# A change to a kernel

A Trainium2 kernel in Tile. Each change is traced through the code before it is run; then its result is given, and at the end why.

## The reference

~~~python
import jax
import jax.numpy as jnp
from jax import lax
import numpy as np
D_MODEL = 2048
BATCH = 1
SEQ = 512
DEPTH = 1
GRID_W = 64
N_MIXERS = 2
N_NA_LAYERS = (DEPTH + N_MIXERS - 1) // N_MIXERS
N_MLA_LAYERS = DEPTH // N_MIXERS
RMS_EPS = 1e-6
NA_HEADS = 16
NA_HEAD_DIM = 128
NA_WIDTH = NA_HEADS * NA_HEAD_DIM
NA_KH_MAX = 8
NA_KW = 16
MLA_HEADS = 16
Q_LORA_RANK = 512
KV_LORA_RANK = 512
QK_NOPE_DIM = 128
QK_ROPE_DIM = 64
QK_HEAD_DIM = QK_NOPE_DIM + QK_ROPE_DIM
V_HEAD_DIM = 128
MLA_WIDTH = MLA_HEADS * V_HEAD_DIM
MLA_IN_DIM = Q_LORA_RANK + KV_LORA_RANK + QK_ROPE_DIM + MLA_WIDTH
ROPE_THETA = 10000.0
Q_BLOCK = 128
kernel_name = "hybrid_na_mla_sandwich_encoder"
def rms_norm(x, g):
    xf = x.astype(jnp.float32)
    y = xf * lax.rsqrt(jnp.mean(xf * xf, axis=-1, keepdims=True) + RMS_EPS)
    return (y * g.astype(jnp.float32)).astype(x.dtype)
def rope_tables(length):
    inv_freq = 1.0 / (ROPE_THETA ** (jnp.arange(0, QK_ROPE_DIM, 2, dtype=jnp.float32) / QK_ROPE_DIM))
    ang = jnp.arange(length, dtype=jnp.float32)[:, None] * inv_freq[None, :]
    return jnp.cos(ang), jnp.sin(ang)
def apply_rope(x, cos, sin):
    xf = x.astype(jnp.float32)
    x1, x2 = xf[..., 0::2], xf[..., 1::2]
    c, s = cos[None, :, None, :], sin[None, :, None, :]
    out = jnp.stack([x1 * c - x2 * s, x1 * s + x2 * c], axis=-1)
    return out.reshape(x.shape).astype(x.dtype)
def neighbourhood_attention(q, k, v, rpb):
    B, L, H, Dh = q.shape
    rows = L // GRID_W
    kh = min(NA_KH_MAX, rows)
    kw = NA_KW
    qg = q.reshape(B, rows, GRID_W, H, Dh)
    kg = k.reshape(B, rows, GRID_W, H, Dh)
    vg = v.reshape(B, rows, GRID_W, H, Dh)
    col = jnp.arange(GRID_W)
    col_start = jnp.clip(col - kw // 2, 0, GRID_W - kw)
    col_idx = col_start[:, None] + jnp.arange(kw)[None, :]
    dc = col_idx - col[:, None] + (kw - 1)
    scale = Dh ** -0.5
    def one_row(r):
        row_start = jnp.clip(r - kh // 2, 0, rows - kh)
        k_rows = lax.dynamic_slice_in_dim(kg, row_start, kh, axis=1)
        v_rows = lax.dynamic_slice_in_dim(vg, row_start, kh, axis=1)
        k_nb = jnp.take(k_rows, col_idx, axis=2)
        v_nb = jnp.take(v_rows, col_idx, axis=2)
        q_r = lax.dynamic_index_in_dim(qg, r, axis=1, keepdims=False)
        s = jnp.einsum('bqhd,bxqyhd->bhqxy', q_r, k_nb).astype(jnp.float32) * scale
        dr = row_start + jnp.arange(kh) - r + (NA_KH_MAX - 1)
        bias = rpb[:, dr[None, :, None], dc[:, None, :]]
        s = s + bias[None].astype(jnp.float32)
        p = jax.nn.softmax(s.reshape(B, H, GRID_W, kh * kw), axis=-1)
        p = p.reshape(B, H, GRID_W, kh, kw).astype(v.dtype)
        return jnp.einsum('bhqxy,bxqyhd->bqhd', p, v_nb)
    out = lax.map(one_row, jnp.arange(rows))
    return jnp.transpose(out, (1, 0, 2, 3, 4)).reshape(B, L, H * Dh)
def dense_attention(q, k, v, scale):
    B, L, H, Dq = q.shape
    Dv = v.shape[-1]
    nb = L // Q_BLOCK
    qb = jnp.transpose(q.reshape(B, nb, Q_BLOCK, H, Dq), (1, 0, 2, 3, 4))
    def one_block(qi):
        s = jnp.einsum('bqhd,bkhd->bhqk', qi, k).astype(jnp.float32) * scale
        p = jax.nn.softmax(s, axis=-1).astype(v.dtype)
        return jnp.einsum('bhqk,bkhd->bqhd', p, v)
    o = lax.map(one_block, qb)
    return jnp.transpose(o, (1, 0, 2, 3, 4)).reshape(B, L, H * Dv)
def na_mixer(h, w_in, rpb):
    B, L, _ = h.shape
    q, k, v, z = jnp.split(h @ w_in, 4, axis=-1)
    shp = (B, L, NA_HEADS, NA_HEAD_DIM)
    o = neighbourhood_attention(q.reshape(shp), k.reshape(shp), v.reshape(shp), rpb)
    return o, z
def mla_mixer(h, w_in, q_norm, w_q_b, kv_norm, w_kv_b):
    B, L, _ = h.shape
    splits = [Q_LORA_RANK, Q_LORA_RANK + KV_LORA_RANK, Q_LORA_RANK + KV_LORA_RANK + QK_ROPE_DIM]
    c_q, c_kv, k_rope, z = jnp.split(h @ w_in, splits, axis=-1)
    q = (rms_norm(c_q, q_norm) @ w_q_b).reshape(B, L, MLA_HEADS, QK_HEAD_DIM)
    kv = (rms_norm(c_kv, kv_norm) @ w_kv_b).reshape(B, L, MLA_HEADS, QK_NOPE_DIM + V_HEAD_DIM)
    cos, sin = rope_tables(L)
    q = jnp.concatenate([q[..., :QK_NOPE_DIM], apply_rope(q[..., QK_NOPE_DIM:], cos, sin)], axis=-1)
    k_r = apply_rope(k_rope[:, :, None, :], cos, sin)
    k = jnp.concatenate([kv[..., :QK_NOPE_DIM],
                         jnp.broadcast_to(k_r, (B, L, MLA_HEADS, QK_ROPE_DIM))], axis=-1)
    v = kv[..., QK_NOPE_DIM:]
    o = dense_attention(q, k, v, QK_HEAD_DIM ** -0.5)
    return o, z
def setup_inputs(seed: int = 0) -> dict:
    key = jax.random.key(seed)
    ks = jax.random.split(key, 13)
    def w(k, shape, fan_in):
        return jax.random.normal(k, shape, jnp.float32) * fan_in ** -0.5
    def gain(k, shape):
        return 1.0 + 0.05 * jax.random.normal(k, shape, jnp.float32)
    return {
        "x": jax.random.normal(ks[0], (BATCH, SEQ, D_MODEL), jnp.float32),
        "norm_pre": gain(ks[1], (DEPTH, D_MODEL)),
        "norm_post": gain(ks[2], (DEPTH, D_MODEL)),
        "na_w_in": w(ks[3], (N_NA_LAYERS, D_MODEL, 4 * NA_WIDTH), D_MODEL),
        "na_rpb": 0.1 * jax.random.normal(ks[4], (N_NA_LAYERS, NA_HEADS, 2 * NA_KH_MAX - 1, 2 * NA_KW - 1), jnp.float32),
        "na_w_out": w(ks[5], (N_NA_LAYERS, NA_WIDTH, D_MODEL), NA_WIDTH),
        "mla_w_in": w(ks[6], (N_MLA_LAYERS, D_MODEL, MLA_IN_DIM), D_MODEL),
        "mla_q_norm": gain(ks[7], (N_MLA_LAYERS, Q_LORA_RANK)),
        "mla_w_q_b": w(ks[8], (N_MLA_LAYERS, Q_LORA_RANK, MLA_HEADS * QK_HEAD_DIM), Q_LORA_RANK),
        "mla_kv_norm": gain(ks[9], (N_MLA_LAYERS, KV_LORA_RANK)),
        "mla_w_kv_b": w(ks[10], (N_MLA_LAYERS, KV_LORA_RANK, MLA_HEADS * (QK_NOPE_DIM + V_HEAD_DIM)), KV_LORA_RANK),
        "mla_w_out": w(ks[11], (N_MLA_LAYERS, MLA_WIDTH, D_MODEL), MLA_WIDTH),
    }
def reference(x, norm_pre, norm_post, na_w_in, na_rpb, na_w_out, mla_w_in, mla_q_norm,
              mla_w_q_b, mla_kv_norm, mla_w_kv_b, mla_w_out):
    for i in range(DEPTH):
        h = rms_norm(x, norm_pre[i])
        j = i // N_MIXERS
        if i % N_MIXERS == 0:
            o, z = na_mixer(h, na_w_in[j], na_rpb[j])
            w_out = na_w_out[j]
        else:
            o, z = mla_mixer(h, mla_w_in[j], mla_q_norm[j], mla_w_q_b[j], mla_kv_norm[j], mla_w_kv_b[j])
            w_out = mla_w_out[j]
        y = (o * jax.nn.silu(z)) @ w_out
        x = x + rms_norm(y, norm_post[i])
    return x
_drawn_inputs = setup_inputs
def setup_inputs(seed=0):
    import zlib
    import numpy as np
    out = dict(_drawn_inputs(seed))
    spreads = {}
    factors = {}
    for name, (base, spread) in spreads.items():
        noise = np.random.default_rng([zlib.crc32(name.encode()), seed]).standard_normal(out[name].shape)
        drawn = base * np.exp(spread * noise) if base else spread * noise
        out[name] = jnp.asarray(drawn.astype(out[name].dtype))
    for name, factor in factors.items():
        out[name] = (out[name] * factor).astype(out[name].dtype)
    return out
~~~

## The kernel

This version passes the check below.

~~~python
from contextlib import ExitStack
import numpy as np
import concourse.bass as bass
import concourse.tile as tile
from concourse import mybir
from concourse._compat import with_exitstack
from concourse.masks import make_identity
F32 = mybir.dt.float32
F32R = mybir.dt.float32r
AF = mybir.ActivationFunctionType
ALU = mybir.AluOpType
P = 128
D = 2048
L = 512
GRID_W = 64
ROWS = L // GRID_W
HEADS = 16
HD = 128
KW = 16
KT = D // P
EPS = 1e-6
SCALE = HD ** -0.5
NEG = -1.0e30
TBL = 48
WARM = 12
SHIFT = P // 2
NSTEP = HEADS // 2
NPASS = 7
KH = KT // 2
SLOTS = NPASS * KH
FIRST = 2 * KT
PLAIN = (0, NSTEP)
SPAN = [FIRST if step in PLAIN else SLOTS for step in range(NSTEP + 2)]
LAST = NSTEP + 1
A11, S1, A12, N2, A22, N4, N3 = range(NPASS)
B11, B12, B21, B22 = range(4)
LATE = (6, 0, 1, 3, 4, 5, 2)
NRAW = 4
AHEAD = 2
class InOrder:
    def __init__(self, tc, engine):
        self.tc, self.engine = tc, engine
    def __getattr__(self, name):
        f = getattr(self.engine, name)
        return lambda *args, **kwargs: self.tc.keep_in_program_order(f(*args, **kwargs))
@with_exitstack
def na_block(ctx: ExitStack, tc: tile.TileContext, xT, x, gpre, gpost, w, rpb, out):
    nc = tc.nc
    sync, dve, act = (InOrder(tc, e) for e in (nc.sync, nc.vector, nc.scalar))
    PSUM = bass.MemoryType.PSUM
    cp = ctx.enter_context(tc.tile_pool(name="cp", bufs=1))
    wp = ctx.enter_context(tc.tile_pool(name="wp", bufs=3))
    ag = ctx.enter_context(tc.tile_pool(name="ag", bufs=1))
    ap = ctx.enter_context(tc.tile_pool(name="ap", bufs=4))
    sp = ctx.enter_context(tc.tile_pool(name="sp", bufs=1))
    pm = ctx.enter_context(tc.tile_pool(name="pm", bufs=1, space=PSUM))
    px = ctx.enter_context(tc.tile_pool(name="px", bufs=2, space=PSUM))
    dp = ctx.enter_context(tc.tile_pool(name="dp", bufs=1, space=bass.MemoryType.DRAM))
    def small(tag, name, dt=F32):
        return ap.tile([P, L], dt, tag=tag, name=name)
    def pair(name):
        return ap.tile([P, 2, L], F32, tag="c", name=name, bufs=6)
    gcol = cp.tile([P, KT], F32, name="gcol")
    nc.scalar.dma_start(gcol, gpre)
    ident = cp.tile([P, P], F32, name="ident")
    make_identity(nc, ident)
    ones = sp.tile([P, P], F32, tag="bm", name="ones")
    nc.vector.memset(ones, 1.0)
    warm = px.tile([P, P], F32, tag="T", name="warm")
    for i in range(WARM):
        nc.tensor.matmul(warm, ones, ones, start=True, stop=True)
    mhalf = cp.tile([P, 4], F32, name="mhalf")
    nc.gpsimd.memset(mhalf, -0.5)
    edge = {}
    for i, zero in ((0, slice(0, 64)), (3, slice(192, 256))):
        edge[i] = cp.tile([P, 256], F32, name=f"edge{i}")
        nc.gpsimd.memset(edge[i][:, zero], 0.0)
    rows = cp.tile([P, 16], F32, name="rows")
    rc, rcy, ms, msy = (rows[:, i : i + 4] for i in range(0, 16, 4))
    part = cp.tile([P, 4, 4], F32, name="part")
    AT = {}
    for k in range(KH):
        for n, ops in enumerate(((A11,), (N4, S1), (A12, A22), (N2, N3))):
            t = ag.tile([P, len(ops), 2, 256], F32R, tag=f"a{k}_{n}", name=f"a{k}_{n}")
            for i, o in enumerate(ops):
                AT[k, o] = (t, i)
    def A(k, o):
        t, i = AT[k, o]
        return t[:, i]
    T = [cp.tile([P, L], F32, name=f"t{k}") for k in range(KH)]
    def load_t(step, q, k):
        (sync if step == 1 and q == B11 else nc.sync).dma_start(T[k], w[step, q, k])
    Z = {}
    wsum = dp.tile([KH, P, L], F32, name="wsum")
    def load_z(k):
        Z[k] = cp.tile([P, L], F32, tag="zw", name=f"zw{k}", bufs=2)
        nc.sync.dma_start(Z[k], w[LAST, B12, k])
    def keep_z(k):
        nc.sync.dma_start(wsum[k], Z.pop(k))
    X = {}
    def load_x(k):
        kk = k % KH
        if k >= KH:
            X[k] = small("v" if kk < 4 else "z", f"x{k}")
        elif kk < 4:
            X[k] = small("qk", f"x{k}")
        else:
            if kk % 2 == 0:
                X["c", kk] = pair(f"x{k}")
            X[k] = X["c", kk - kk % 2][:, kk % 2, :]
        nc.sync.dma_start(X[k], xT[k])
    def split_a(k, src, o, scalar=None, vector=None):
        t, i = AT[k, o]
        src = src.rearrange("p (a b) -> p a b", b=256)
        n = src.shape[1]
        hi, lo = t[:, i : i + n, 0, :], t[:, i : i + n, 1, :]
        (scalar or nc.scalar).copy(hi, src)
        (vector or nc.vector).tensor_tensor(lo, src, hi.bitcast(F32), ALU.subtract)
    def take(k, scalar=None):
        if k < KH:
            split_a(k, X[k][:, 0:256], A11, scalar)
            split_a(k, X[k][:, 256:512], N4, scalar)
        else:
            split_a(k - KH, X[k], A12)
    def take_x(k):
        scalar = act if k < 4 else nc.scalar
        scalar.activation(X[k], X[k], AF.Copy, scale=gcol[:, k : k + 1])
        take(k, scalar)
    def sum_x(k):
        x0, x1 = X[k], X[k + KH]
        h0, h1 = slice(0, 256), slice(256, 512)
        dve.tensor_tensor(x1[:, h1], x0[:, h1], x1[:, h1], ALU.subtract)
        dve.tensor_tensor(x0[:, h1], x0[:, h0], x0[:, h1], ALU.subtract)
        dve.tensor_tensor(x0[:, h0], x0[:, h0], x1[:, h1], ALU.subtract)
        dve.tensor_tensor(x1[:, h0], x1[:, h0], x0[:, h0], ALU.subtract)
    x_v = x.rearrange("(r c) d -> c r d", c=GRID_W)
    out_v = out.rearrange("(r c) d -> c r d", c=GRID_W)
    def square_x(i):
        j, n = divmod(i, 2)
        ns = slice(2 * n * L, 2 * (n + 1) * L)
        t = pair(f"sq{i}")
        if j == 0:
            sync.dma_start(t[0:64], x_v[56:64, :, ns])
            sync.dma_start(t[64:128], x_v[0:8, :, ns])
        else:
            sync.dma_start(t, x_v[16 * j - 8 : 16 * j + 8, :, ns])
        return lambda: act.activation(t, t, AF.Square, accum_out=part[:, j, n : n + 1])
    def rstd():
        nc.vector.reduce_sum(ms, part[:, :, 0:2], axis=mybir.AxisListType.X)
        nc.vector.tensor_scalar(ms, ms, 1.0 / D, EPS, ALU.mult, ALU.add)
        nc.gpsimd.tensor_tensor(rc, ms, mhalf, ALU.pow)
    N = sum(SPAN)
    def base(step):
        return sum(SPAN[:step])
    def where(m):
        step = 0
        while m >= SPAN[step]:
            m -= SPAN[step]
            step += 1
        p, k = divmod(m, KT if step in PLAIN else KH)
        return step, LATE[p] if step == LAST else p, k
    def is_raw(m):
        step, p, _ = where(m)
        return step in PLAIN or p not in ((0, 1, 6) if step == LAST else (0, 6))
    def late_prep(m):
        i, rest = divmod(m - (N - 4 * KH + 1), 3)
        return [N - KH + i] if 0 <= i < KH and not rest else []
    def sum_prep(m):
        m -= base(NSTEP)
        at_m = {6 + 2 * k: [k] for k in range(KH)}
        for k in range(KH):
            at_m.setdefault(22 + 2 * k if k < KH - 2 else 15 + 2 * k, []).append(KH + k)
        return [N + j for j in at_m.get(m, ())]
    raws, at_prep = {}, {}
    preps = [j for m in range(N - KH) for j in [m] + late_prep(m) + sum_prep(m)]
    place = {m: i for i, m in enumerate(preps)}
    seq = [m for m in preps if m >= N or is_raw(m)]
    for i, m in enumerate(seq):
        e = max(place[m] - 6, place[seq[i - NRAW]] if i >= NRAW else 0)
        if i > 2:
            at_prep.setdefault(preps[e], []).append(m)
    def load_raw(m):
        raws[m] = wp.tile([P, L], F32, tag="raw", name=f"raw{m}", bufs=NRAW)
        if m >= N:
            i, k = divmod(m - N, KH)
            nc.sync.dma_start(raws[m], w[LAST, (B11, B22)[i], k])
            return
        step, p, k = where(m)
        if step in PLAIN:
            src = w[step, (B11, B12, B21, B22)[p + 2 * (k // KH)], k % KH]
        else:
            src = w[step, (None, B12, B21, B22, B21, B22, B22)[p], k]
        (nc.scalar if m < 2 else nc.sync).dma_start(raws[m], src)
    W = {}
    def prep(m):
        if m >= N:
            i, k = divmod(m - N, KH)
            t = T[k] if i and k < KH - 2 else Z[k]
            nc.vector.tensor_tensor(t, t, raws.pop(m), ALU.add)
            for r in at_prep.get(m, ()):
                load_raw(r)
            return
        step, p, k = where(m)
        plain = step in PLAIN
        if step == 0 and p == 0:
            take_x(k)
        src = raws.pop(m) if is_raw(m) else Z[k] if (step, p) == (LAST, 6) and k >= KH - 2 else T[k]
        if not plain and p in (1, 3, 4) and (step, p) != (LAST, 1):
            nc.vector.tensor_tensor(T[k], T[k], src, ALU.add)
            src = T[k]
        if m >= N - KH:
            hi, lo = (A(k, o).rearrange("p a b -> p (a b)") for o in (S1, N3))
        else:
            hi, lo = (wp.tile([P, L], F32R, tag=t, name=f"{t}{m}") for t in ("hi", "lo"))
        W[m] = (hi, lo)
        if m == 0:
            nc.vector.tensor_copy(hi, src)
        else:
            (act if m < 4 else nc.scalar).copy(hi, src)
        nc.vector.tensor_tensor(lo, src, hi.bitcast(F32), ALU.subtract)
        if plain:
            if step == 0 and p == 1 and k >= KH:
                load_t(1, B11, k - KH)
        elif p == 4 and step < LAST:
            load_t(step, B12, k)
        elif p == 5 and step < LAST:
            nc.vector.tensor_tensor(T[k], T[k], src, ALU.add)
        elif p == 6 and (step + 1 < NSTEP or step == LAST and k < KH - 2):
            load_t(min(step + 1, LAST), B11, k)
        elif p == 0 and step == LAST:
            nc.sync.dma_start(T[k], wsum[k])
        for r in at_prep.get(m, ()):
            load_raw(r)
    U, C = {}, {}
    def chain(p):
        return "XYXYZYZ"[p]
    def begins(step, p):
        return p in (0, 1, 6 if step == LAST else 4)
    def mm_plain(m):
        step, n, k = where(m)
        if k == 0:
            if n == 0:
                U[n] = [pm.tile([P, L], F32, tag=f"u{j}", name=f"u{step}_0_{j}") for j in range(4)]
            else:
                U[n] = [px.tile([P, L], F32, tag="ST"[j // 2], name=f"u{step}_1_{j}") for j in range(4)]
        hi, lo = W.pop(m)
        kk = k % KH
        a = (A(kk, A11), A(kk, N4)) if k < KH else (A(kk, A12), A(kk, A22))
        ops = [
            (a[j // 2][:, i, j % 2 * P : j % 2 * P + P], w, j, i2)
            for i2, (i, w) in enumerate(((0, hi), (1, hi), (0, lo)))
            for j in range(4)
        ]
        if k == KT - 1:
            ops.sort(key=lambda op: op[2])
        for l, r, j, i in ops:
            nc.tensor.matmul(U[n][j], l, r, start=k == 0 and i == 0, stop=k == KT - 1 and i == 2)
            if step and k == KT - 1 and i == 2:
                finish(n, j, U[n][j], small(("v", "qk")[n], f"y{n}_{j}"))
    def take_first(n, j):
        c = C.setdefault(0, {})
        name = ("11", "12", "21", "22")[n + j // 2 * 2]
        if j % 2 == 0:
            c[name] = pair(f"c{name}_0")
        if n == 0:
            nc.scalar.copy(c[name][:, j % 2, :], U[n][j])
        else:
            nc.scalar.activation(c[name][:, j % 2, :], U[n][j], AF.Copy, scale=rc[:, j : j + 1])
    def mm_seven(m):
        step, p, k = where(m)
        c = chain(p)
        if begins(step, p) and k == 0:
            b = (step + (c == "Y")) % 2
            if step == LAST and c == "X":
                U[c] = [px.tile([P, L], F32, tag="T", name=f"u{step}{c}{s}") for s in range(2)]
            else:
                U[c] = [pm.tile([P, L], F32, tag=f"u{2 * b + s}", name=f"u{step}{c}{s}") for s in range(2)]
        if m >= N - KH:
            s, kk = divmod(2 * k, KH)
            for j in (kk, kk + 1):
                products(N - KH + j, (s,))
            if kk + 2 == KH:
                finish(2, s, U["X"][s], C[LAST]["11"][:, s, :])
                final(s)
        else:
            products(m, (0, 1))
            W.pop(m)
            if k == KH - 1:
                combine(step, p)
    def products(m, halves):
        step, p, k = where(m)
        c = chain(p)
        hi, lo = W[m]
        a = A(k, p)
        ops = [(a[:, i, s * P : (s + 1) * P], w, s, n) for n, (i, w) in enumerate(((0, hi), (1, hi), (0, lo))) for s in halves]
        if k == KH - 1:
            ops.sort(key=lambda op: op[2])
        for l, r, s, n in ops:
            nc.tensor.matmul(
                U[c][s],
                l,
                r,
                start=begins(step, p) and k == 0 and n == 0,
                stop=k == KH - 1 and n == 2,
                skip_group_check=True,
            )
    def combine(step, p):
        u = U[chain(p)]
        c = C.setdefault(step, {})
        if step == LAST:
            combine_last(c, u, p)
        elif p == 0:
            c["12"] = pair(f"s1_{step}")
            for s in range(2):
                nc.scalar.copy(c["12"][:, s, :], u[s])
        elif p == 1:
            c["21"] = pair(f"s5_{step}")
            for s in range(2):
                nc.scalar.copy(c["21"][:, s, :], u[s])
        elif p == 2:
            c["11"] = pair(f"c11_{step}")
            for s in range(2):
                nc.scalar.activation(c["11"][:, s, :], u[s], AF.Copy, scale=rc[:, s : s + 1])
        elif p == 3:
            c["22"] = pair(f"e_{step}")
            for s in range(2):
                nc.vector.tensor_tensor(c["22"][:, s, :], u[s], c["12"][:, s, :], ALU.subtract)
            nc.vector.tensor_tensor(c["21"], c["22"], c["21"], ALU.subtract)
        elif p == 4:
            for s in range(2):
                nc.vector.tensor_tensor(c["22"][:, s, :], u[s], c["22"][:, s, :], ALU.add)
        elif p == 5:
            for s in range(2):
                nc.vector.tensor_tensor(c["12"][:, s, :], u[s], c["12"][:, s, :], ALU.subtract)
            for s in range(2):
                scale_c(c["12"], s, 0)
        else:
            for s in range(2):
                nc.vector.tensor_tensor(c["21"][:, s, :], u[s], c["21"][:, s, :], ALU.subtract)
                nc.vector.tensor_tensor(c["22"][:, s, :], c["22"][:, s, :], u[s], ALU.subtract)
            for s in range(2):
                scale_c(c["21"], s, 2)
            for s in range(2):
                scale_c(c["22"], s, 2)
    def combine_last(c, u, p):
        if p == 6:
            c["22"] = pair("s7")
            for s in range(2):
                nc.scalar.copy(c["22"][:, s, :], u[s])
        elif p == 0:
            c["12"], c["11"] = pair("s1"), pair("c11")
            for s in range(2):
                nc.scalar.copy(c["12"][:, s, :], u[s])
                nc.vector.tensor_tensor(c["22"][:, s, :], u[s], c["22"][:, s, :], ALU.add)
        elif p == 1:
            c["21"] = pair("s5")
            for s in range(2):
                nc.vector.tensor_tensor(c["21"][:, s, :], u[s], c["12"][:, s, :], ALU.add)
        else:
            for key in {3: ("22", "21"), 4: ("21",), 5: ("12",)}[p]:
                for s in range(2):
                    nc.vector.tensor_tensor(c[key][:, s, :], u[s], c[key][:, s, :], ALU.subtract)
            if p == 5:
                for s in range(2):
                    finish(3, s, c["12"][:, s, :])
    def scale_c(t, s, j):
        nc.scalar.activation(t[:, s, :], t[:, s, :], AF.Copy, scale=rc[:, j + s : j + s + 1])
    T_of, q_of, k_of, z_of, v_of, bm_of, s_of, p_of, pt_of, col_of = ({} for _ in range(10))
    graw = dp.tile([HEADS, P, L], F32, name="graw")
    def split_v(pr, half):
        src = C[pr][("12", "22")[half]][:, :, 0:256]
        hi = ap.tile([P, 2, 256], F32R, tag="v", name=f"vh{pr}_{half}")
        lo = ap.tile([P, 2, 256], F32R, tag="v", name=f"vl{pr}_{half}")
        nc.scalar.copy(hi, src)
        nc.vector.tensor_tensor(lo, src, hi.bitcast(F32), ALU.subtract)
        v_of[pr, half] = (hi, lo)
    def turn(h, kind):
        pr, b = divmod(h, 2)
        cols, at = (("12", "22"), 256 + b * P) if kind == "z" else (("11", "21"), 2 * b * P + (kind == "k") * P)
        t = px.tile([P, L], F32, tag="T", name=f"t{kind}{h}")
        for j in range(4):
            src = C[pr][cols[j // 2]][:, j % 2, at : at + P]
            if j:
                dst = t[:, j * P - SHIFT : (j + 1) * P - SHIFT]
            else:
                dst = bass.AP(t.tensor, t.offset + L - SHIFT, [t.ap[0], [SHIFT - L, 2], [1, SHIFT]])
            nc.tensor.transpose(dst, src, ident)
        T_of[h, kind] = t
    def split_q(h):
        t = T_of.pop((h, "q"))
        hi, lo = small("qk", f"q{h}h", F32R), small("qk", f"q{h}l", F32R)
        nc.scalar.activation(hi, t, AF.Copy, scale=SCALE)
        nc.vector.scalar_tensor_tensor(lo, t, SCALE, hi.bitcast(F32), ALU.mult, ALU.subtract)
        q_of[h] = (hi, lo)
    def split(t, name):
        hi, lo = small("qk", f"{name}h", F32R), small("qk", f"{name}l", F32R)
        nc.scalar.copy(hi, t)
        nc.vector.tensor_tensor(lo, t, hi.bitcast(F32), ALU.subtract)
        return hi, lo
    def split_k(h):
        k_of[h] = split(T_of.pop((h, "k")), f"k{h}")
    def gate0(h):
        t = T_of[h, "z"]
        a, m = small("z", f"za{h}"), small("z", f"zm{h}")
        nc.scalar.activation(a, t, AF.Abs)
        nc.scalar.activation(m, t, AF.Relu, scale=-1.0)
        z_of[h] = (a, m)
    def gate1(h):
        a, m = z_of[h]
        nc.scalar.activation(a, a, AF.Tanh, scale=0.5)
        nc.scalar.activation(m, m, AF.Exp, scale=-1.0)
    def gate2(h):
        a, m = z_of[h]
        nc.vector.scalar_tensor_tensor(a, a, 1.0, m, ALU.add, ALU.mult)
        nc.vector.tensor_tensor(m, T_of.pop((h, "z")), a, ALU.mult)
        z_of[h] = m
    def load_bias(h):
        bm_of[h] = sp.tile([P, 3, 256], F32, tag="bm", name=f"bm{h}")
        nc.sync.dma_start(bm_of[h], rpb[h])
    WIN = {0: (0, 64), 1: (64, 256), 2: (192, 0), 3: (256, 192)}
    VALID = {0: (64, 256), 1: (0, 256), 2: (0, 256), 3: (0, 192)}
    def scores(h, a):
        qh, ql = q_of[h]
        kh, kl = k_of[h]
        s = px.tile([P, L], F32, tag="S", name=f"s{h}_{a}")
        for i in ((0, 1), (3, 2))[a]:
            tok, col = WIN[i]
            for n, (l, r) in enumerate(((qh, kh), (qh, kl), (ql, kh))):
                nc.tensor.matmul(
                    s[:, col : col + 256], l[:, i * P : (i + 1) * P], r[:, tok : tok + 256], start=n == 0, stop=n == 2
                )
        s_of[h, a] = s
    def add_bias(h, a):
        if a == 0:
            col = sp.tile([P, 16], F32, tag="col", name=f"col{h}")
            col_of[h] = [col[:, i : i + 4] for i in range(0, 16, 4)]
        mx, _, nm, _ = col_of[h]
        for i in ((0, 1), (3, 2))[a]:
            lo, hi = VALID[i]
            base = 256 * (i % 2)
            p = edge[i] if i in (0, 3) else sp.tile([P, 256], F32, tag=f"p{i}", name=f"p{h}_{i}")
            nc.vector.tensor_tensor_reduce(
                out=p[:, lo:hi],
                in0=s_of[h, a][:, base + lo : base + hi],
                in1=bm_of[h][:, (0, 1, 1, 2)[i], lo:hi],
                op0=ALU.add,
                op1=ALU.max,
                scale=1.0,
                scalar=-3.0e38,
                accum_out=mx[:, i : i + 1],
            )
            p_of[h, i] = p
        c = slice(2 * a, 2 * a + 2)
        nc.vector.tensor_scalar(nm[:, c], mx[:, c], -1.0, None, ALU.mult)
    def exps(h, a):
        _, sm, nm, rs = col_of[h]
        for i in ((0, 1), (3, 2))[a]:
            lo, hi = VALID[i]
            p = p_of[h, i][:, lo:hi]
            nc.scalar.activation(p, p, AF.Exp, bias=nm[:, i : i + 1], accum_out=sm[:, i : i + 1])
        c = slice(2 * a, 2 * a + 2)
        nc.vector.reciprocal(rs[:, c], sm[:, c])
    def norm(h, a):
        rs = col_of[h][3]
        for i in ((0, 1), (3, 2))[a]:
            lo, hi = VALID[i]
            p = p_of[h, i][:, lo:hi]
            nc.scalar.activation(p, p, AF.Copy, scale=rs[:, i : i + 1])
    def turn_p(h, a):
        src = (((0, 0), (3, 1), (0, 1), (1, 0)), ((1, 1), (2, 0), (2, 1), (3, 0)))[a]
        t = px.tile([P, L], F32, tag="T", name=f"pt{h}_{a}")
        for j, (i, half) in enumerate(src):
            nc.tensor.transpose(t[:, j * P : (j + 1) * P], p_of[h, i][:, half * P : (half + 1) * P], ident)
        T_of[h, a] = t
    def split_p(h, a):
        pt_of[h, a] = split(T_of.pop((h, a)), f"pt{h}_{a}")
    def pv(h):
        o = px.tile([P, L], F32, tag="T", name=f"o{h}")
        pr, b = divmod(h, 2)
        first = True
        for j, a, half, dst in (
            (0, 0, 0, bass.AP(o.tensor, o.offset, [o.ap[0], [3 * P, 2], [1, P]])),
            (2, 1, 0, o[:, P : 3 * P]),
            (1, 0, 1, o[:, 0 : 2 * P]),
            (3, 1, 1, o[:, 2 * P : 4 * P]),
        ):
            ph, pl = pt_of[h, a]
            vh, vl = (t[:, j % 2, b * P : (b + 1) * P] for t in v_of[pr, j // 2])
            m = slice(half * 256, half * 256 + 256)
            for n, (l, r) in enumerate(((vh, ph), (vh, pl), (vl, ph))):
                rr = r[:, m]
                if j == 0:
                    rr = rr.rearrange("p (a b) -> p a b", b=P)
                nc.tensor.matmul(dst, l, rr, start=first, stop=(j == 3 and n == 2), skip_group_check=True)
                first = False
        T_of[h, "o"] = o
    def gated(h):
        g = z_of[h]
        nc.vector.scalar_tensor_tensor(g, T_of.pop((h, "o")), 0.5, g, ALU.mult, ALU.mult)
        if h >= HEADS - 2:
            X[h] = g
    def keep_g(h):
        if h < HEADS - 2:
            nc.gpsimd.dma_start(graw[h], z_of[h])
    def fetch_g(h):
        if h < KH:
            X[h] = T[h]
        else:
            if h % 2 == 0:
                X["c", h] = pair(f"gr{h}")
            X[h] = X["c", h - h % 2][:, h % 2, :]
        nc.gpsimd.dma_start(X[h], graw[h])
    beside = {}
    def at(m, f, *args):
        beside.setdefault(m, []).append(lambda: f(*args))
    HEAD = (
        (0, turn, "k"),
        (1, split_k),
        (1, turn, "q"),
        (2, split_q),
        (2, turn, "z"),
        (3, gate0),
        (3, scores, 0),
        (4, gate1),
        (5, scores, 1),
        (5, add_bias, 0),
        (6, gate2),
        (7, exps, 0),
        (8, add_bias, 1),
        (10, exps, 1),
        (12, norm, 0),
        (13, norm, 1),
        (15, turn_p, 0),
        (16, split_p, 0),
        (17, turn_p, 1),
        (18, split_p, 1),
        (20, pv),
        (21, gated),
        (23, keep_g),
    )
    def when(h, c):
        pr, b = divmod(h, 2)
        m = base(pr + 1)
        return m + c + (3, 26)[b] if pr < NSTEP - 1 else m + (2, 8)[b] + c * 3 // 10
    for h in range(HEADS):
        for c, f, *args in HEAD:
            at(when(h, c), f, h, *args)
        late = h in (0, HEADS - 1)
        at(when(h, 0) - (4 if late else 11), load_bias, h)
    for pr in range(NSTEP):
        at(base(pr + 1) - 4 if pr else base(1) + 1, split_v, pr, 0)
        at(base(pr + 1) + 2, split_v, pr, 1)
    def early(c):
        return base(NSTEP) + (c if c >= 0 else 2 * c)
    for h in range(HEADS):
        if h < HEADS - 2:
            at(early(h - 5), fetch_g, h)
            at(early(h - 2), take, h)
        else:
            at(when(h, 23), take, h)
    pending = {}
    def begin(i):
        pending[i] = square_x(i)
    for i in range(8):
        at(10 + 2 * i, begin, i)
        at(15 + 2 * i, lambda i=i: pending.pop(i)())
    at(30, rstd)
    for j in range(4):
        at(KT + 1 + j, take_first, 0, j)
        at(FIRST - 1, lambda j=j: scale_c(C[0][("11", "21")[j // 2]], j % 2, j // 2 * 2))
    for j in range(4):
        at(FIRST - 1, take_first, 1, j)
    for step in PLAIN:
        for k in range(KH):
            at(base(step) + KT - 1 + 2 * k, sum_x, k)
            at(base(step) + KT + 2 * k, lambda k=k: split_a(k, X[k], N2, act, dve))
            if step:
                at(base(step) + KT + 2 * k, load_t, LAST, B12 if k < KH - 2 else B11, k)
            at(base(step) + KT + 1 + 2 * k, lambda k=k: split_a(k, X[k + KH], N4, act, dve))
    ms3 = ms
    yg, xres, gb = {}, {}, {}
    def load_gb(n):
        if n % 2 == 0:
            gb["c", n] = pair(f"gpost{n}")
        gb[n] = gb["c", n - n % 2][:, n % 2, :]
        sync.dma_start(gb[n], gpost[n * L : (n + 1) * L].partition_broadcast(P))
    def finish(n, t, src, dst=None):
        col = slice(t, t + 1)
        y = yg[n, t] = src if dst is None else dst
        rest = px.tile([P, L], F32, tag="S", name=f"ysq{n}_{t}") if n > 1 else dst
        i = n if n < 2 else 5 - n
        def weigh():
            nc.scalar.activation(rest, src, AF.Square, accum_out=part[:, t, i : i + 1])
            nc.vector.tensor_tensor(y, src, gb[n], ALU.mult)
        if n == 1:
            at(base(LAST) + 1 + 2 * (t ^ 2), weigh)
            return
        weigh()
        if i == 2:
            nc.vector.reduce_sum(ms3[:, col], part[:, t, 0:3], axis=mybir.AxisListType.X)
            nc.vector.tensor_scalar(ms3[:, col], ms3[:, col], 1.0 / D, EPS, ALU.mult, ALU.add)
        if i == 3:
            nc.vector.tensor_scalar(msy[:, col], part[:, t, 3:4], 1.0 / D, ms3[:, col], ALU.mult, ALU.add)
            nc.gpsimd.tensor_tensor(rcy[:, col], msy[:, col], mhalf[:, 0:1], ALU.pow)
    def final(t, qs=range(4)):
        col = slice(t, t + 1)
        for q in qs:
            r = xres[t, q]
            nc.vector.scalar_tensor_tensor(r, yg[q, t], rcy[:, col], r, ALU.mult, ALU.add)
            eng = nc.scalar if t == 1 and q % 2 else nc.sync
            eng.dma_start(out_v[16 * t : 16 * t + 16, :, q * L : (q + 1) * L], r)
    def load_res(t, q):
        if t > 1:
            k = 4 * (t - 2) + q
            xres[t, q] = ag.tile([P, L], F32, tag=f"a{k}_0", name=f"xres{t}{q}")
        elif t == 1:
            xres[t, q] = small("z", f"xres{t}{q}")
        else:
            xres[t, q] = T[q]
        sync.dma_start(xres[t, q], x_v[16 * t : 16 * t + 16, :, q * L : (q + 1) * L])
    for k in range(KH):
        at(base(NSTEP) + 1 + 2 * k, load_z, k)
        at(base(NSTEP) + 5 + 2 * k, keep_z, k)
    for k in (KH - 2, KH - 1):
        at(base(NSTEP) + 8 + 2 * k, load_z, k)
    for n in range(4):
        at(base(NSTEP) + 11 + n, load_gb, n)
    for q in range(4):
        at(base(LAST) + 4 + 3 * q, load_res, 1, q)
        at(base(LAST) + 4 * KH + 3 + 2 * q, load_res, 0, q)
    for i in range(KH):
        at(base(LAST) + 2 * KH + 5 * i // 2, load_res, 2 + i // 4, i % 4)
    for s in range(2):
        for n, key in ((2, "21"), (3, "22")):
            at(base(LAST) + (7 - n) * KH + 1 + 2 * s, lambda n=n, key=key, s=s: finish(n, 2 + s, C[LAST][key][:, s, :]))
        for q in range(4):
            at(base(LAST) + 5 * KH + 5 + 2 * s + q // 2, final, 2 + s, (q,))
    for k in range(4):
        load_x(k)
        if k < 3:
            load_raw(k)
    nc.scalar.preload_act_table_set("exp_and_others")
    for m in range(-AHEAD, N):
        if m + AHEAD < N - KH:
            prep(m + AHEAD)
            for j in late_prep(m + AHEAD) + sum_prep(m + AHEAD):
                prep(j)
        if 0 <= m and m + 4 < KT:
            load_x(m + 4)
        if m < 0:
            continue
        (mm_plain if where(m)[0] in PLAIN else mm_seven)(m)
        for f in beside.get(m, ()):
            f()
def _bias(rpb):
    flat = np.pad(rpb[:, ::-1, ::-1], ((0, 0), (0, 0), (8, TBL - 39))).reshape(HEADS, -1)
    c, r, a, b = np.ogrid[0:16, 0:ROWS, 0:32, 0:ROWS]
    rel = flat[:, c + TBL * r + 7 * TBL + 31 - a - TBL * b].reshape(HEADS, P, 256)
    tab = np.full((HEADS, P, 3, 256), NEG, np.float32)
    for typ, i in ((0, 0), (1, 1), (2, 3)):
        for c in range(16):
            col = 16 * i + c
            lo = min(max(col - KW // 2, 0), GRID_W - KW)
            for kc in range(32):
                key = 16 * i - 8 + kc
                if lo <= key < lo + KW and 0 <= key < GRID_W:
                    at = slice(c * ROWS, (c + 1) * ROWS), slice(kc * ROWS, (kc + 1) * ROWS)
                    tab[:, at[0], typ, at[1]] = rel[:, at[0], at[1]]
    return tab
def kernel(x, norm_pre, norm_post, na_w_in, na_rpb, na_w_out, **unused):
    import concourse.bacc as bacc
    from concourse.bass_utils import run_bass_kernel_spmd
    x2 = np.asarray(x).reshape(L, D)
    xT = x2.reshape(ROWS, GRID_W, KT, P).transpose(2, 3, 1, 0).reshape(KT, P, L)
    xT = np.roll(xT, SHIFT, axis=2)
    gpre = np.asarray(norm_pre)[0].reshape(KT, P).T
    w5 = np.asarray(na_w_in)[0].reshape(2, KH, P, 4, NSTEP, 2, HD)
    w = np.empty((NSTEP + 2, 2, 2, KH, P, L), np.float32)
    for half in range(2):
        for side, units in enumerate((((0, 0), (1, 0), (0, 1), (1, 1)), ((2, 0), (2, 1), (3, 0), (3, 1)))):
            for i, (kind, b) in enumerate(units):
                w[:NSTEP, half, side, :, :, i * HD : (i + 1) * HD] = w5[half, :, :, kind, :, b].transpose(2, 0, 1, 3)
    w[NSTEP:] = np.asarray(na_w_out)[0].reshape(2, KH, P, 2, 2, L).transpose(3, 0, 4, 1, 2, 5)
    w = w.reshape(NSTEP + 2, 4, KH, P, L)
    feeds = {
        "xT": xT,
        "x": x2,
        "gpre": gpre,
        "gpost": np.asarray(norm_post)[0],
        "w": w,
        "rpb": _bias(np.asarray(na_rpb)[0]),
    }
    feeds = {k: np.ascontiguousarray(v) for k, v in feeds.items()}
    nc = bacc.Bacc("TRN2", target_bir_lowering=False, num_devices=1)
    aps = {k: nc.dram_tensor(f"in_{k}", v.shape, mybir.dt.from_np(v.dtype), kind="ExternalInput").ap() for k, v in feeds.items()}
    out = nc.dram_tensor("out", (L, D), F32, kind="ExternalOutput").ap()
    with tile.TileContext(nc) as tc:
        na_block(tc, *(aps[k] for k in ("xT", "x", "gpre", "gpost", "w", "rpb")), out)
    r = run_bass_kernel_spmd(nc, [{f"in_{k}": v for k, v in feeds.items()}], core_ids=[0])
    return r.results[0]["out"].reshape(1, L, D)
~~~

## The check

Each version is built for the chip and then run in the instruction-level simulator with its race detector on. The run must end, and the outputs must be finite and agree with the reference within bounds. A version can fail by a data race, a semaphore race, a deadlock, NaN or inf, wrong values, a read of memory that it has not written, or a refusal by the build. The simulator fills memory that was never written with NaN and refuses most reads of bytes that still belong to an earlier tile. Tile gives a tile its slot at its first write; tiles of one tag take their slots in the order in which the code first writes them, while other ready work may be reordered; a deadlock over slots is found when the kernel is built. The race detector takes semaphore waits and drains, with what follows from them, as order. Queue order serves between TensorE's matmuls and transposes, except in the row-tile case below; on another engine it does not order a compute instruction's write after an earlier compute instruction's read, whatever the distance. It also counts as data races, when nothing orders them, two engines on one PSUM bank and 32-partition quadrant, reads included; two matmuls from different row tiles of one tiling mode into one bank and quadrant; and two Pool instructions in which different Q7 cores both read or both write the same 16 partitions, the cores being counted from each operand's start partition. A wait on an engine's compute instruction covers its earlier compute instructions. Most reads of SBUF or PSUM bytes last written under another tensor's name are refused, padding included.

## Change 1, to the kernel above

~~~diff
--- before.py
+++ after.py
@@ -34,7 +34,7 @@
 LAST = NSTEP + 1
 A11, S1, A12, N2, A22, N4, N3 = range(NPASS)
 B11, B12, B21, B22 = range(4)
-LATE = (6, 0, 1, 3, 4, 5, 2)
+LATE = (6, 1, 0, 3, 4, 5, 2)
 NRAW = 4
 AHEAD = 2
 class InOrder:
@@ -161,9 +161,9 @@
         return step, LATE[p] if step == LAST else p, k
     def is_raw(m):
         step, p, _ = where(m)
-        return step in PLAIN or p not in ((0, 1, 6) if step == LAST else (0, 6))
+        return step in PLAIN or (p in (0, 2, 3, 4) if step == LAST else p not in (0, 6))
     def late_prep(m):
-        i, rest = divmod(m - (N - 4 * KH + 1), 3)
+        i, rest = divmod(m - (N - 5 * KH + 1), 3)
         return [N - KH + i] if 0 <= i < KH and not rest else []
     def sum_prep(m):
         m -= base(NSTEP)
@@ -189,7 +189,7 @@
         if step in PLAIN:
             src = w[step, (B11, B12, B21, B22)[p + 2 * (k // KH)], k % KH]
         else:
-            src = w[step, (None, B12, B21, B22, B21, B22, B22)[p], k]
+            src = w[step, (B11, B12, B21, B22, B21, B22)[p], k]
         (nc.scalar if m < 2 else nc.sync).dma_start(raws[m], src)
     W = {}
     def prep(m):
@@ -221,13 +221,13 @@
         if plain:
             if step == 0 and p == 1 and k >= KH:
                 load_t(1, B11, k - KH)
-        elif p == 4 and step < LAST:
-            load_t(step, B12, k)
+        elif p == 4:
+            load_t(step, B22 if step == LAST else B12, k)
         elif p == 5 and step < LAST:
             nc.vector.tensor_tensor(T[k], T[k], src, ALU.add)
-        elif p == 6 and (step + 1 < NSTEP or step == LAST and k < KH - 2):
-            load_t(min(step + 1, LAST), B11, k)
-        elif p == 0 and step == LAST:
+        elif p == 6 and step + 1 < NSTEP:
+            load_t(step + 1, B11, k)
+        elif p == 6 and step == LAST and k < KH - 2:
             nc.sync.dma_start(T[k], wsum[k])
         for r in at_prep.get(m, ()):
             load_raw(r)
@@ -253,6 +253,8 @@
         ]
         if k == KT - 1:
             ops.sort(key=lambda op: op[2])
+        elif step and n == 0 and k == 0:
+            ops.sort(key=lambda op: op[2] > 1)
         for l, r, j, i in ops:
             nc.tensor.matmul(U[n][j], l, r, start=k == 0 and i == 0, stop=k == KT - 1 and i == 2)
             if step and k == KT - 1 and i == 2:
@@ -347,15 +349,16 @@
             c["22"] = pair("s7")
             for s in range(2):
                 nc.scalar.copy(c["22"][:, s, :], u[s])
+        elif p == 1:
+            c["21"] = pair("s5")
+            for s in range(2):
+                nc.scalar.copy(c["21"][:, s, :], u[s])
         elif p == 0:
             c["12"], c["11"] = pair("s1"), pair("c11")
             for s in range(2):
+                for key in ("22", "21"):
+                    nc.vector.tensor_tensor(c[key][:, s, :], u[s], c[key][:, s, :], ALU.add)
                 nc.scalar.copy(c["12"][:, s, :], u[s])
-                nc.vector.tensor_tensor(c["22"][:, s, :], u[s], c["22"][:, s, :], ALU.add)
-        elif p == 1:
-            c["21"] = pair("s5")
-            for s in range(2):
-                nc.vector.tensor_tensor(c["21"][:, s, :], u[s], c["12"][:, s, :], ALU.add)
         else:
             for key in {3: ("22", "21"), 4: ("21",), 5: ("12",)}[p]:
                 for s in range(2):
@@ -575,7 +578,10 @@
             at(base(step) + KT - 1 + 2 * k, sum_x, k)
             at(base(step) + KT + 2 * k, lambda k=k: split_a(k, X[k], N2, act, dve))
             if step:
-                at(base(step) + KT + 2 * k, load_t, LAST, B12 if k < KH - 2 else B11, k)
+                if k < KH - 2:
+                    at(base(step) + KT + 2 * k, load_t, LAST, B12, k)
+                else:
+                    at(base(step) + KT + 2 * k, nc.sync.dma_start, T[k], wsum[k])
             at(base(step) + KT + 1 + 2 * k, lambda k=k: split_a(k, X[k + KH], N4, act, dve))
     ms3 = ms
     yg, xres, gb = {}, {}, {}
@@ -591,7 +597,8 @@
         i = n if n < 2 else 5 - n
         def weigh():
             nc.scalar.activation(rest, src, AF.Square, accum_out=part[:, t, i : i + 1])
-            nc.vector.tensor_tensor(y, src, gb[n], ALU.mult)
+            if i < 3 or t > 1:
+                nc.vector.tensor_tensor(y, src, gb[n], ALU.mult)
         if n == 1:
             at(base(LAST) + 1 + 2 * (t ^ 2), weigh)
             return
@@ -600,8 +607,10 @@
             nc.vector.reduce_sum(ms3[:, col], part[:, t, 0:3], axis=mybir.AxisListType.X)
             nc.vector.tensor_scalar(ms3[:, col], ms3[:, col], 1.0 / D, EPS, ALU.mult, ALU.add)
         if i == 3:
-            nc.vector.tensor_scalar(msy[:, col], part[:, t, 3:4], 1.0 / D, ms3[:, col], ALU.mult, ALU.add)
+            (dve if t < 2 else nc.vector).tensor_scalar(msy[:, col], part[:, t, 3:4], 1.0 / D, ms3[:, col], ALU.mult, ALU.add)
             nc.gpsimd.tensor_tensor(rcy[:, col], msy[:, col], mhalf[:, 0:1], ALU.pow)
+            if t < 2:
+                dve.tensor_tensor(y, src, gb[n], ALU.mult)
     def final(t, qs=range(4)):
         col = slice(t, t + 1)
         for q in qs:
@@ -626,10 +635,10 @@
     for n in range(4):
         at(base(NSTEP) + 11 + n, load_gb, n)
     for q in range(4):
-        at(base(LAST) + 4 + 3 * q, load_res, 1, q)
-        at(base(LAST) + 4 * KH + 3 + 2 * q, load_res, 0, q)
+        at(base(LAST) + 3 + 3 * q, load_res, 1, q)
+        at(base(LAST) + 5 * KH + q, load_res, 0, q)
     for i in range(KH):
-        at(base(LAST) + 2 * KH + 5 * i // 2, load_res, 2 + i // 4, i % 4)
+        at(base(LAST) + 3 * KH + 1 + 2 * i, load_res, 2 + i // 4, i % 4)
     for s in range(2):
         for n, key in ((2, "21"), (3, "22")):
             at(base(LAST) + (7 - n) * KH + 1 + 2 * s, lambda n=n, key=key, s=s: finish(n, 2 + s, C[LAST][key][:, s, :]))
~~~

### Trace

1. Hunks in order.
- `LATE`: last-step passes run 6,1,0,3,4,5,2, where they ran 6,0,1,3,4,5,2.
- `is_raw`: last-step raws are passes 0,2,3,4. `late_prep`: starts at N-39, where it was N-31.
- `load_raw`: the source tuple gains B11 at index 0 and drops index 6.
- `prep`: pass 4 reloads `T[k]` in the last step too (B22); pass 6 of the last step reloads `wsum[k]`; the reload at p 0 goes.
- `mm_plain`: the k 0 matmuls of step 8 do banks j 0,1 first.
- `combine_last`: new pass 1 and pass 0 arithmetic on tag `c` pairs.
- Step 8 `at` calls: T[6], T[7] take `wsum`.
- `finish`: the gain multiply for n 2, t<2 moves after the msy/pow lines, through `dve`.
- `load_res`: the times move; the tiles are z, T and a{k}_0.

2. Positions in the last step, counted from base(9) (N = base+56): pass 6 at 0-7, 1 at 8-15, 0 at 16-23, 3 at 24-31, 4 at 32-39, 5 at 40-47, 2 at 48-55. A prep runs two iterations earlier, before that iteration's matmuls.

3. Weights. Does each pass get its block? `prep(m>=N)` leaves B11+B12 in Z, and `keep_z` stores that as wsum. It also leaves B12+B22 in T[0..5] and in the second Z[6], Z[7]. Pass 6 reads those.
- After it, T[0..5] receives wsum. T[6], T[7] received it at base(8)+28 and +30.
- Pass 1 is not raw and is excluded from the add by `(step, p) != (LAST, 1)`, so its weight is B11+B12.
- Pass 0 takes raw B11 and leaves T alone. Pass 3 adds B22 into T; pass 4 adds B21, giving all four.
- T is then loaded with B22, and pass 5 reads T = B22. Pass 2 takes raw B21.
These are the earlier blocks. Tuple index 6 is never reached, since pass 6 is raw nowhere. Steps 1-7 use indices 1..5 (B12,B21,B22,B21,B22), unchanged.

4. Is wsum written before the moved reads? `keep_z(k)` runs at base(8)+5+2k, at the latest +19. The reads are at +28, +30 and from base(9)-2. `at(..., nc.sync.dma_start, T[k], wsum[k])` slices the DRAM tile at registration, but the slice is only a view and the instruction is traced later; Tile orders the DRAM write and read. In the same iteration `split_a(k, X[k], N2, ...)` is registered ahead of this DMA, so T[6] = X[6] has been read before the overwrite in program order, and Tile makes the DMA wait.

5. Products, with M for each pass. Pass 6: c22 = M6. Pass 1: c21 = M1 from chain Y. Pass 0: c22 = M0+M6, c21 = M0+M1, c12 = M0. Pass 3 has Y = M1+M3: c22 = M1+M3-M0-M6, c21 = M3-M0. Pass 4 has Z = M6+M4: c21 = M4+M6-M3+M0. Pass 5: c12 = M1+M3+M5-M0. Earlier, c21 after passes 0 and 1 was likewise M1+M0. All the names exist at use: "22" and "21" are made before pass 0 reads them.

6. PSUM. Z sits in u2,u3 from position 0. Y begins at 8 in u0,u1, X at 16 in both T slots. Step 8 left U[1][2], U[1][3] in T, and they are last read by `weigh` at base+1 and +3. No other T tile is made after that, so X holds both to the end. Between pass 1 and pass 3 ScalarE copies Y; pass 3 continues with `start` false on the same tiles. `begins` is true for 0, 1, 6, so each chain clears once. In pass 0 VectorE reads u[s] twice and ScalarE once; Tile serializes two engines on one bank. The Trainium skill's PSUM page says even reads collide, so that serialization is what closes it. The vector operands are one PSUM and one SBUF.

7. `mm_plain` sort. The key `op[2] > 1` is stable: j 0,1 run with i 0,1,2, then j 2,3. `start` remains i==0 for each bank and comes first there. Step 7's final chain Z is in u2,u3, so the order only delays those. No value changes.

8. Late preps. Weight k of pass 2 is written over A(k,S1) and A(k,N3). The prep place is base+17+3k, the loop iteration base+15+3k. S1 was read by the matmuls at base+8+k, N3 at base+k. k 0: 15 against 8; k 3: 24 against 11; k 7: 36 against 15. Each overwrite follows its reads, and Tile adds the wait. All eight are there before base+48. N4 and N2 share those tiles but lie at the other index.

9. Raw slots (4). Load i hangs on prep `e = max(place[m] - 6, place[seq[i - NRAW]])`, both terms rising with i and both below place[m]. So the slot's former user has been popped, and first writes keep seq order. `seq` is rebuilt from the new `is_raw`, pass 0 included, so pops match loads. No cycle over slots follows.

10. Does T hold B22 long enough? Pass 5 prep of k runs at iteration base+38+k; `load_res(0,q)` runs at base+40+q on T[q], q<4. q 0: 38 then 40; q 3: 41 then 43. The load of B22 at prep of pass 4 (iteration base+30+k) follows the add, hi copy and lo subtract there. Had the old time, base+35+2q, stayed, q 0 would have clobbered B22; the moved line closes that.

11. xres tiles under tags a{k}_0. Pass 0 now reads A11 at 16+k; the loads are at 25+2k. k 0: 16 then 25; k 7: 23 then 39. `final(2..3)` starts at base+45. The tags have one slot each with equal bytes (2048 per partition), so the slot changes hands after the last matmul. `load_res(1,q)` at base+3,6,9,12 takes tag z, whose X[14] and X[15] are last read at base(8)+29 and +31, the latter one before base(9).

12. Tag c, 6 slots. In the last step: gpost0, gpost2, s7, s5, s1, c11, six in all; the gr pairs are last read by base(8)+27. c11 is first written only in `finish(2, ...)`, after all the others, so the new s5-before-s1 order blocks nothing.

13. `finish`. For n 2, t<2: Square reads U["X"][t] into an S tile, msy, pow, then `dve.tensor_tensor(y, src, gb[n])`. Is y ready for `final(t)`? final is called after finish, and its read of yg[2,t] depends on that write. For n 3, i is 2, so weigh still multiplies. For t>1 it multiplies in weigh too. The kept order msy, y, msy, y is program order and depends on nothing later.

14. Nothing found fails. The riskiest access is pass 5's read of T against `load_res(0,q)`, closed by `at(base(LAST) + 5 * KH + q, load_res, 0, q)`, which falls two iterations after the prep. Next is the overwrite of S1, closed by position 15+3k against 8+k. The forecast is a pass.

Verdict before the run: it passes the check (chance of passing: 91 in 100).

### Result

The version passed the check. It also gave the right result on a Trainium2 chip.

## Why change 1 passed

A near version produced NaN or inf:

~~~text
NonfiniteError: wsum_148 has 65536 nan elements, 100%
~~~

From that version to this one:

~~~diff
--- before.py
+++ after.py
@@ -228,5 +228,5 @@
         elif p == 6 and step + 1 < NSTEP:
             load_t(step + 1, B11, k)
-        elif p == 6 and k < KH - 2:
+        elif p == 6 and step == LAST and k < KH - 2:
             nc.sync.dma_start(T[k], wsum[k])
         for r in at_prep.get(m, ()):
~~~

The riskiest place is who may read `wsum`. It is a DRAM tile with no contents until `keep_z` runs at base(8)+5+2k, that is +5 to +19. The branch beside it, `elif p == 6 and step + 1 < NSTEP`, is true for steps 1 to 6 only. Pass 6 of step 7 therefore falls through to the next test. There `step == LAST` stops it, and only the last step fetches `wsum[k]` through this branch: its preps run from base(9)-2 = base(8)+30, after every store.

The near version tests only `k < KH - 2`. Step 7 then issues `nc.sync.dma_start(T[k], wsum[k])` from its preps for k = 0 to 5, at iterations base(8)-10 to base(8)-5, 15 (k = 0) to 20 (k = 5) iterations ahead of the matching store. The message reports `wsum_148` with 65536 NaN elements; 128 × 512 = 65536 is exactly one `wsum[k]` block. Which k it was is not printed; k = 0 is likely, being first. The rule comes from the check: memory never written holds NaN. In the code before the change, the fetch sat under `p == 0 and step == LAST`, so the guard moved with it.

The trace in hindsight. The forecast was right. Step 4 came closest: it set stores up to base(8)+19 against reads at +28, +30 and from base(9)-2, and those numbers recount. It took the last-step guard for granted, though, and never asked which branch pass 6 of step 7 enters, which is where the near version broke. Step 14 ranks T[q] against `load_res(0,q)` highest; that order holds (38 then 40, 41 then 43) but is not where the near version failed. The simulator pass settles the doubts over raw slots in step 9, tag `c` in step 12 and the bank sharing in step 6 for the checker; the correct chip result is separate evidence.

To carry over. When a reload from a scratch DRAM tile moves into an `elif` chain keyed by pass, list every step that falls through the earlier conditions, and check that each one reaching the read comes after the matching store, the one that writes the block it reads.
